# A change to a kernel

A Trainium2 kernel in raw Bass. Each change is traced through the code before it is run; then its result is given, and at the end why.

## The inputs

From the reference program:

~~~python
D_MODEL = 1024
BATCH = 1
SEQ = 256
DEPTH = 2
DEC_BATCH = 8
DEC_SEQ = 4
PAST_LEN = 256
PAGE_SIZE = 128
HEAD_DIM = 64
ATT_HEADS = 8
KV_HEADS = 4
GQA_GROUP = ATT_HEADS // KV_HEADS
ATT_WIDTH = ATT_HEADS * HEAD_DIM
KV_WIDTH = KV_HEADS * HEAD_DIM
MOBA_BLOCK = 256
MOBA_TOPK = 3
Q_BLOCK = 64
ROPE_THETA = 10000.0
HG_HEADS = 4
HG_DK = 64
HG_DV = 64
HG_WIDTH = HG_HEADS * HG_DV
HG_CHUNK = 64
CONV_CH = 256
CONV_W = 3
MIX_WIDTH = ATT_WIDTH + HG_WIDTH + CONV_CH
N_MEM = 256
XA_HEADS = 4
XA_HEAD_DIM = 64
XA_WIDTH = XA_HEADS * XA_HEAD_DIM
D_FF = 2816
FFN_CONV_W = 3
EPS = 1e-6
IN_SPLITS = (ATT_WIDTH, KV_WIDTH, KV_WIDTH, HG_HEADS * HG_DK, HG_HEADS * HG_DK,
             HG_HEADS * HG_DV, HG_HEADS * HG_DV, CONV_CH, CONV_CH, CONV_CH)
IN_WIDTH = ATT_WIDTH + 2 * KV_WIDTH + 2 * HG_HEADS * HG_DK + 2 * HG_HEADS * HG_DV + 3 * CONV_CH
kernel_name = 'moba_hgrn2_shortconv_hybrid_step'
~~~

The reference program's inputs, by name, type and shape:

~~~text
x_prompt: float32 [1, 256, 1024]
x_sample: float32 [8, 4, 1024]
cache_k: float32 [2, 20, 128, 4, 64]
cache_v: float32 [2, 20, 128, 4, 64]
cache_mem_k: float32 [2, 8, 256, 4, 64]
cache_mem_v: float32 [2, 8, 256, 4, 64]
state_hgrn: float32 [2, 8, 4, 64, 64]
state_conv: float32 [2, 8, 2, 256]
state_ffn: float32 [2, 8, 2, 5632]
page_table: int32 [8, 2]
mem_prompt: float32 [1, 256, 1024]
g_mix: float32 [2, 1024]
w_in: float32 [2, 1024, 2816]
w_out: float32 [2, 1024, 1024]
hg_lb_logits: float32 [2, 256]
hg_norm_g: float32 [2, 256]
conv_w: float32 [2, 3, 256]
g_xattn: float32 [2, 1024]
g_mem: float32 [2, 1024]
w_xq: float32 [2, 1024, 256]
w_mk: float32 [2, 1024, 256]
w_mv: float32 [2, 1024, 256]
w_xo: float32 [2, 256, 1024]
g_ffn: float32 [2, 1024]
w_up: float32 [2, 1024, 5632]
ffn_conv_w: float32 [2, 3, 5632]
w_down: float32 [2, 2816, 1024]
g_final: float32 [1024]
~~~

## The kernel

This version passes the check below. Parts that the changes do not touch are left out, as marked.

~~~python
from contextlib import ExitStack
import concourse.bass as bass
import numpy as np
from concourse import mybir
ALU = mybir.AluOpType
ACT = mybir.ActivationFunctionType
AX_X = mybir.AxisListType.X
F32 = mybir.dt.float32
I32 = mybir.dt.int32
P = 128
D_MODEL, SEQ, DEPTH = 1024, 256, 2
DEC_BATCH, DEC_SEQ, PAGE, N_PAGES = 8, 4, 128, 2
HD = 64
N_MEM = 256
D_FF = 2816
EPS = 1e-6
SCALE = HD ** -0.5
NS = DEC_BATCH * DEC_SEQ
N = SEQ + NS
KT_D = D_MODEL // P
FT = D_FF // P
# ... lines 22 to 37 left out
LEVELS = [1, 2, 4, 8, 16, 32, 64]
C_IDENT, C_PERM, C_ONES, C_BLK, C_COS, C_SIN = 0, 128, 256, 384, 512, 512 + N
# ... lines 40 to 42 left out
C_N = C_SEL + DEC_BATCH
M_LEVEL = {m: P + 64 * i for i, m in enumerate(LEVELS)}
M_N = P + 64 * len(LEVELS)
def constants():
# ... lines 47 to 73 left out
    for h in LEVELS:
        c = np.arange(64)[None, :]
        s = np.arange(P)[:, None]
        m[:, M_LEVEL[h]:M_LEVEL[h] + 64] = (s // (2 * h) == c // h) & (s % (2 * h) < h)
    return f, m
# ... lines 79 to 187 stand in the diff
    for m in range(8):
        a("D", "down", m)
# ... lines 190 to 215 stand in the diff
    banks = Banks()
    with ExitStack() as ctx:
        def sb(name, *shape, dt=F32):
            return ctx.enter_context(nc.sbuf_tensor(name, list(shape), dt))
        def sem(name):
            return ctx.enter_context(nc.semaphore(name))
        ps = ctx.enter_context(nc.psum_tensor("banks", [P, 8, 512], F32))
        con = sb("con", P, C_N)
        mask = sb("mask", P, M_N, dt=I32)
        pages = sb("pages", 1, DEC_BATCH * N_PAGES, dt=I32)
        X = sb("X", P, KT_D, N)
        XG = sb("XG", P, KT_D, N)
        acc = sb("acc", P, N)
        sqr = sb("sqr", P, N)
        ring = sb("ring", P, SLOTS, 2048)
        rawk = sb("rawk", P, 2, 2, 256)
        keysT = sb("keysT", P, 2, DEC_BATCH, 256)
# ... lines 233 to 235 left out
        mv = sb("mv", P, 2, 256)
        mix = sb("mix", P, KT_D, N)
        par = sb("par", P, DEPTH * R_LAYER + 8)
        fpar = sb("fpar", P, DEPTH * 3, 2 * FT)
# ... lines 240 to 242 left out
        small = sb("small", P, 96)
# ... lines 244 to 247 left out
        def ph(*shape, parts=P):
            n = int(np.prod(shape))
            v = phase[0:parts, used[0]:used[0] + n]
            used[0] += n
            assert used[0] <= 18600, used[0]
            if len(shape) > 1:
                names = "abcd"[:len(shape)]
                v = v.rearrange(f"p ({' '.join(names)}) -> p {' '.join(names)}", **dict(zip(names, shape)))
            return v
# ... lines 257 to 262 left out
        hf = ph(2, N)
        hq = ph(2, N)
        hk = ph(2, N)
        hi = ph(2, N)
# ... lines 267 to 274 left out
        cb = ph(2, N)
# ... lines 276 to 295 left out
        used[0] = 0
        yrow = ph(3, D_MODEL)
# ... lines 298 to 306 stand in the diff
        ident = con[:, C_IDENT:C_IDENT + P]
        perm = con[:, C_PERM:C_PERM + P]
        ones = con[:, C_ONES:C_ONES + P]
        blk = con[:, C_BLK:C_BLK + P]
# ... lines 311 to 317 stand in the diff
        s0_in = sem("s0_in")
        cstate_in = sem("cstate_in")
        ustate_in = sem("ustate_in")
# ... lines 321 to 327 stand in the diff
            "mem_scaled", "lb_d", "lb_exp", "lb_ready", "y_tile")}
        block = ctx.enter_context(nc.Block())
        dma_count = {}
        total = [0] * SLOTS
        for l in range(DEPTH):
# ... lines 333 to 341 left out
        def wait_emptied(eng, l, step, *args):
            who, count = banks.before[banks.of[l, step, args]]
            eng.wait_ge(emptied[who], count)
        def bank(l, step, *args):
            return ps[:, banks.of[l, step, args] % 8, :]
        def last_use(l, n):
# ... lines 348 to 352 left out
            if kind == "xo":
                return fill_no(l, "xo", 7)
            if kind == "up":
                return fill_no(l, "up", i // 2 * 2 + 1, i % 2)
            if kind == "down":
# ... lines 358 to 382 stand in the diff
                    slot = ring[:, g % SLOTS]
                    if g >= SLOTS:
                        sp.wait_ge(filled, last_use(*divmod(g - SLOTS, len(CHUNKS))))
                    got = loaded[g % SLOTS]
                    def load(src, dst=slot.rearrange("p (k c) -> p k c", c=256)):
                        sp.dma_start(dst, src).then_inc(got, 16)
# ... lines 389 to 420 left out
        def _(pool):
# ... lines 422 to 438 left out
            def layer_loads(l):
# ... lines 440 to 447 left out
                for g in range(UG):
                    src = a["state_ffn"][l].rearrange("b w f -> (b w) f")[:, g * UJ * P:(g + 1) * UJ * P]
                    pool.dma_start(ustr[16 * g:16 * g + 16], src).then_inc(ustate_in, 16)
# ... lines 451 to 455 left out
            for l, step, args, who in banks.steps:
# ... lines 457 to 478 left out
                elif (step, args) == ("in", ("hg", 1)):
                    pe_done(pool, l, "in", "hg", 1)
                    for k in range(KT_D):
# ... lines 482 to 488 stand in the diff
                    wait_emptied(pool, l, "turn_mk", 1)
# ... lines 490 to 495 stand in the diff
                            con[0:NS, C_SEL:C_SEL + 8].unsqueeze(2).broadcast_to([NS, 8, HD]), ALU.mult)
                    last.then_inc(s["vexp_ready"], 1)
                elif step == "turn_past":
# ... lines 499 to 502 left out
                elif step == "cstate_out":
                    wait_emptied(pool, l, "cstate_out")
                    store(conv_prompt[l, 0], cvo[0:2])
                    store(conv_sample[l].rearrange("b w c -> (b w) c"), cvo[2:18])
                elif step == "sq":
                    p = args[0]
                    if p:
                        pe_done(pool, l, "ss", 0)
# ... lines 511 to 516 stand in the diff
                        dst = qs[rows_i].rearrange("p (b x) -> p b x", x=144)[:, :, 8 * i:8 * i + 8]
                        g_.tensor_copy(dst.rearrange("p b (g s) -> p b g s", g=2), src)
# ... lines 519 to 521 left out
                elif (step, args) == ("so", (1,)):
                    pe_done(pool, l, "so", 1)
                    for b in range(DEC_BATCH):
                        src = a["cache_mem_v"][l, b].rearrange("(t p) h d -> p t (h d)", p=P)
                        pool.dma_start(vals[:, b], src).then_inc(vals_in, 16)
                elif step == "hstate":
# ... lines 528 to 534 stand in the diff
                elif step == "yq":
                    pe_done(pool, l, "ss", 1)
                    g_.memset(qs, 0.0)
                    wait_emptied(pool, l, "xq", 1)
# ... lines 539 to 546 left out
                elif step == "up":
# ... lines 548 to 550 left out
                    if (i, ab) == (0, 0):
                        pe_done(pool, l, "ssq", 2)
                        pool.wait_ge(stored, 16 * (l * STORES_LAYER + STORES_MIXER))
                        wait_emptied(pool, l, "ustate_in", 1)
                    if i >= 2:
                        pool.wait_ge(s["h_tile"], FT * l + i - 1)
# ... lines 557 to 561 left out
                    wait_emptied(pool, l, "up", i, ab)
# ... lines 563 to 576 left out
                    store(y_sample.rearrange("b s d -> (b s) d"), yrow[0:NS, 2])
            pool.wait_ge(stored, 16 * (DEPTH * STORES_LAYER + 2))
# ... lines 579 to 585 stand in the diff
            def guess(src_ready, count):
                ac(ln[:], vv[:], ACT.Ln)
                act.drain()
# ... lines 589 to 614 stand in the diff
                    wait_emptied(act, l, step, *args)
                    guess(None, 0)
                elif step == "gates":
                    if l:
                        act.wait_ge(stored, 16 * l * STORES_LAYER)
                    wait_emptied(act, l, "in", "hf", 1)
                    ac(hf, e1, ACT.Sigmoid)
                    ac(hk, e1, ACT.Sigmoid, scale=-1.0)
                    wait_emptied(act, l, "in", "hq", 1)
                    ac(hq, e2, ACT.Sigmoid).then_inc(s["sigmoids"], 1)
                elif (step, args) == ("in", ("hg", 1)):
                    wait_emptied(act, l, "in", "hg", 1)
                    act.wait_ge(s["gates_ready"], l + 1)
                    ac(e1, hgs, ACT.Sigmoid).then_inc(s["silu_gate_in"], 1)
# ... lines 629 to 639 left out
                elif step == "mv":
                    if l and args[0] == 0:
                        act.wait_ge(stored, 16 * l * STORES_LAYER)
                    take(l, step, args, mv[:, args[0]], bank(l, step, *args)[:, 0:256]).then_inc(emptied["A"], 1)
                elif step == "turn_mk":
                    take(l, step, args, mko[:, args[0]], bank(l, step, *args)[:, 0:256]).then_inc(emptied["A"], 1)
                elif step in ("turn_past", "turn_cmem"):
                    src = bank(l, step, *args).rearrange("p (k m) -> p k m", k=2)
                    take(l, step, args, keysT[:, :, args[0]], src).then_inc(emptied["A"], 1)
# ... lines 649 to 654 left out
                elif step == "as":
# ... lines 656 to 658 left out
                    ac(prob[:, i, 0:P], prob[:, i, 0:P], ACT.Exp, bias=small[:, c + 4:c + 5], scale=SCALE,
                       accum_out=small[:, c + 8:c + 9])
                    ac(prob[:, i, P:384], prob[:, i, P:384], ACT.Exp, bias=small[:, c + 5:c + 6], scale=SCALE,
                       accum_out=small[:, c + 9:c + 10]).then_inc(s["att_exp"], 1)
# ... lines 663 to 669 left out
                elif step == "ss":
                    act.wait_ge(s["s_max"], 2 * l + args[0] + 1)
                    ac(probs, probs, ACT.Exp, bias=small[:, 49:50], scale=SCALE,
                       accum_out=small[:, 50:51]).then_inc(s["s_exp"], 1)
# ... lines 674 to 694 left out
                elif step == "ys":
                    act.wait_ge(s["y_max"], l + 1)
                    ac(probs[:, 0:256], bank(l, "ys")[:, 0:256], ACT.Exp, bias=small[:, 53:54], scale=SCALE,
                       accum_out=small[:, 54:55]).then_inc(emptied["A"], 1)
                elif step == "xs":
# ... lines 700 to 704 left out
                    for q in (0, 1):
                        last = ac(prob[:, h % 2, 256 * q:256 * q + 256], bank(l, "xs", h)[:, 256 * q:256 * q + 256],
                                  ACT.Exp, bias=small[:, c + 2 + q:c + 3 + q], scale=SCALE,
                                  accum_out=small[:, c + 4 + q:c + 5 + q])
# ... lines 709 to 727 left out
                elif step == "up":
# ... lines 729 to 734 left out
                    ac(yab[i % 2][ab][:, 0:304], uab[i % 2][ab][:, 0:304], ACT.Identity,
                       scale=fpar[:, 3 * l, c:c + 1]).then_inc(s["u_c0"], 1)
                elif step == "gate":
                    i = args[0]
                    act.wait_ge(s["u_ya"], FT * l + i + 1)
                    ac(sil[i % 2][:, 0:304], yab[i % 2][0][:, 0:304], ACT.Silu).then_inc(s["u_silu"], 1)
# ... lines 741 to 745 left out
                elif step == "y":
                    t, h = args
                    n = P if t < 2 else NS
                    if (t, h) == (0, 0):
                        act.wait_ge(stored, 16 * DEPTH * STORES_LAYER)
                    take(l, step, args, yrow[0:n, t, 512 * h:512 * h + 512], bank(l, step, t, h)[0:n]).then_inc(emptied["A"], 1)
        @block.tensor
        def _(pe):
# ... lines 754 to 761 left out
            def xg(l, stage, k):
                pe.wait_ge(s["xg_tile"], 24 * l + 8 * stage + k + 1)
# ... lines 764 to 772 left out
            fill = -1
            for l, step, args, who in banks.steps:
                if who == "op":
                    continue
                fill += 1
                if fill >= 8:
                    w_, count = banks.before[fill - 8]
# ... lines 780 to 792 stand in the diff
                elif step == "turn_mem":
                    k = args[0]
                    pe.wait_ge(s["mem_scaled"], 1)
                    for t in (0, 1):
                        last = tr(o[:, P * t:P * t + P], memin[:, t, P * k:P * k + P], ident[:])
                elif step == "ssq":
                    pe.wait_ge(s["sumsq"], 3 * l + args[0] + 1 if l < DEPTH else 3 * DEPTH + 1)
                    last = mm(o[:, 0:N], ones, acc[:], start=True, stop=True)
                elif step == "in":
                    part, m = args
# ... lines 803 to 813 left out
                elif step in ("turn_hi", "turn_k", "turn_v", "turn_ke"):
# ... lines 815 to 817 left out
                    if step == "turn_hi":
                        wait_emptied(pe, l, "in", "hi", 1)
# ... lines 820 to 907 left out
                elif step in ("diag", "diag_s"):
# ... lines 909 to 911 left out
                    for t in (0, 1) if step == "diag" else (2,):
                        for p in (0, 1):
                            n, c = (P, slice(P * t, P * t + P)) if t < 2 else (NS, slice(SEQ, N))
                            at = P * (2 * t + p) if t < 2 else NS * p
                            last = mm(o[0:n, at:at + n], hk[r, p, c], hq[r, p, c], start=True, stop=True)
                elif step == "level":
# ... lines 918 to 920 left out
                    for t in (0, 1, 2) if m < DEC_SEQ else (0, 1):
                        for p in (0, 1):
                            n, c = (P, slice(P * t, P * t + P)) if t < 2 else (NS, slice(SEQ, N))
                            at = 64 * (2 * t + p) if t < 2 else 256 + NS // 2 * p
# ... lines 925 to 974 left out
                elif step == "ys":
                    pe.wait_ge(s["y_q"], l + 1)
                    wait_emptied(pe, l, "turn_cmem", 7)
# ... lines 978 to 981 left out
                elif step == "xs":
                    h = args[0]
                    wait_emptied(pe, l, "xq", 1)
# ... lines 985 to 993 left out
                elif step == "xov":
                    p = args[0]
                    wait_emptied(pe, l, "xt", 2 * p + 1)
# ... lines 997 to 1004 left out
                elif step == "yo":
                    p = args[0]
                    wait_emptied(pe, l, "yt")
# ... lines 1008 to 1012 left out
                elif step == "xo":
                    m = args[0]
                    chunk(l, "xo", 0)
                    g = l * len(CHUNKS) + index["xo", 0]
                    w = ring[:, g % SLOTS].rearrange("p (k c) -> p k c", k=2)
                    wait_emptied(pe, l, "yo", 1)
                    for k in (0, 1):
                        last = mm(o[:, 0:N], w[:, k, P * m:P * m + P], mix[:, k], start=k == 0, stop=k == 1)
                elif step == "up":
                    i, ab = args
                    last = project(o, chunk(l, "up", i // 2 * 2 + ab), slice(P * (i % 2), P * (i % 2) + P), l, 2)
                elif step == "down":
                    m = args[0]
                    for c3, (k0, k1) in enumerate(DOWN_K):
                        w = chunk(l, "down", m // 2 * 3 + c3)
                        pe.wait_ge(s["h_tile"], FT * l + k1)
                        for k in range(k0, k1):
                            last = mm(o[:, 0:N], w[:, k - k0, P * (m % 2):P * (m % 2) + P], hT[:, k], start=k == 0, stop=k == FT - 1)
                elif step == "ustate_out":
                    pe.wait_ge(s["u_last"], 2 * FT * (l + 1))
# ... lines 1033 to 1046 left out
        def _(dve):
# ... lines 1048 to 1050 left out
            def put(l, step, *args):
                dve.wait_ge(filled, fill_no(l, step, *args))
                return bank(l, step, *args)
# ... lines 1054 to 1062 stand in the diff
                        last.then_inc(s["sumsq"], 1)
            def residual(l, step, m):
                b_ = put(l, step, m)
                v.tensor_tensor(X[:, m], X[:, m], b_[:, 0:N], ALU.add).then_inc(emptied["D"], 1)
                squares(m, 0)
            def newton(r, x, t):
                v.tensor_tensor(t, r, r, ALU.mult)
                drain()
                v.tensor_tensor(t, t, x, ALU.mult)
                drain()
                v.tensor_scalar(t, t, -0.5, 1.5, ALU.mult, ALU.add)
                drain()
                v.tensor_tensor(r, r, t, ALU.mult)
                drain()
            def rms(l, step, arg, width):
                b_ = put(l, step, arg)
                drain()
                v.tensor_scalar(vv[:], b_[:, 0:N], 1.0 / width, EPS, ALU.mult, ALU.add).then_inc(emptied["D"], 1)
                guesses[0] += 1
                dve.wait_ge(s["rms_guess"], guesses[0])
                newton(Rn[:], vv[:], sqr[:])
            def softmax_scale(rows_, c, tiles):
                pass
            def sampled(x):
# ... lines 1087 to 1123 stand in the diff
                    squares(k, 0)
                elif step == "ssq":
                    if l and l < DEPTH and args[0] == 0:
# ... lines 1127 to 1135 left out
                elif step == "in":
                    part, m = args
# ... lines 1138 to 1140 left out
                    if part == "ch":
                        v.tensor_tensor(sqr[:], b_[:, 0:N], Rn[:], ALU.mult).then_inc(emptied["D"], 1)
                        drain()
                        v.tensor_tensor(uc[:, m, 2:258], sqr[:, 0:SEQ], yc[:, m, 0:SEQ], ALU.mult)
                        v.tensor_tensor(padded(uc[:, m])[:, :, 2:6], sampled(sqr[:, SEQ:N]), sampled(yc[:, m, SEQ:N]), ALU.mult)
                        drain()
                    else:
                        v.tensor_tensor(dst[part][:, m, 0:N], b_[:, 0:N], Rn[:], ALU.mult).then_inc(emptied["D"], 1)
# ... lines 1149 to 1154 stand in the diff
                    drain()
                    v.tensor_tensor(x, x, sqr[:], ALU.add).then_inc(s["roped"], 1)
                    drain()
                elif step == "gates":
                    dve.wait_ge(s["sigmoids"], l + 1)
# ... lines 1160 to 1164 left out
                    v.tensor_tensor(hq, hq, e2, ALU.mult).then_inc(s["gates_ready"], 1)
# ... lines 1166 to 1190 left out
                elif step == "as":
# ... lines 1192 to 1196 left out
                    v.tensor_tensor(prob[:, i, 0:384], b_[:, 0:384], con[:, C_MASKA:C_MASKA + 384], ALU.add).then_inc(emptied["D"], 1)
# ... lines 1198 to 1212 left out
                elif step == "ss":
# ... lines 1214 to 1217 left out
                    v.tensor_tensor(probs[:, 256:N], b_[:, 256:N], con[:, C_MASKS:C_MASKS + NS], ALU.add).then_inc(emptied["D"], 1)
# ... lines 1219 to 1222 left out
                elif step == "snorm":
                    dve.wait_ge(s["s_exp"], 2 * l + args[0] + 1)
                    v.reciprocal(small[:, 51:52], small[:, 50:51])
                    drain()
                    v.tensor_scalar(probs, probs, small[:, 51:52], None, ALU.mult).then_inc(s["s_p"], 1)
                elif step == "diag":
                    i = args[0]
# ... lines 1230 to 1235 stand in the diff
                    i = args[0]
                    b_ = put(l, step, i)
                    v.copy_predicated(scs[0:NS, i], mask[0:NS, 0:NS].unsqueeze(1).broadcast_to([NS, 2, NS]),
                                      b_[0:NS, 0:2 * NS].rearrange("p (x c) -> p x c", x=2)).then_inc(emptied["D"], 1)
                    if i:
                        v.tensor_tensor(hq, hq, hf, ALU.mult).then_inc(s["h_level"], 1)
# ... lines 1242 to 1274 left out
                    v.tensor_copy(sc[:, args[0], 4:6], b_[:, 0:256].rearrange("p (x c) -> p x c", x=2)).then_inc(emptied["D"], 1)
                elif step == "hstate_s":
# ... lines 1277 to 1283 left out
                    v.tensor_tensor(newS[:, k], newS[:, k], b_.rearrange("p (b v) -> p b v", b=8), ALU.add).then_inc(emptied["D"], 1)
                elif step == "ho":
                    k = args[0]
                    b_ = put(l, step, k)
                    v.tensor_copy(e2[:, k], b_[:, 0:N]).then_inc(emptied["D"], 1)
                    drain()
                    v.tensor_tensor(hi[:, k], e2[:, k], e2[:, k], ALU.mult).then_inc(s["h_square"], 1)
                elif step == "hn":
                    k = args[0]
                    if k == 0:
                        dve.wait_ge(s["silu_gate_in"], l + 1)
# ... lines 1295 to 1303 left out
                elif step == "xq":
                    b_ = put(l, step, *args)
                    v.tensor_tensor(qT[:, args[0]], b_[:, 0:N], Rn[:], ALU.mult).then_inc(emptied["D"], 1)
                elif step == "ys":
                    b_ = put(l, step)
# ... lines 1309 to 1314 stand in the diff
                    v.tensor_scalar(probs[:, 0:256], probs[:, 0:256], small[:, 55:56], None, ALU.mult).then_inc(s["y_p"], 1)
                elif step == "xs":
                    h = args[0]
                    c = 60 + 8 * (h % 2)
                    b_ = put(l, step, h)
# ... lines 1320 to 1325 stand in the diff
                    for q in (0, 1):
                        t = prob[:, h % 2, 256 * q:256 * q + 256]
                        last = v.tensor_scalar(t, t, small[:, c + 6 + q:c + 7 + q], None, ALU.mult)
                    last.then_inc(s["x_p"], 1)
                elif step == "up":
# ... lines 1331 to 1333 left out
                    if i >= 2:
                        dve.wait_ge(s["u_c0"], 2 * FT * l + 2 * i + ab - 3)
                        dve.wait_ge(s["u_last"], 2 * FT * l + 2 * i + ab - 3)
                    v.tensor_tensor(u[:, 2:258], b_[:, 0:SEQ], Rn[:, 0:SEQ], ALU.mult)
                    v.tensor_tensor(padded(u)[:, :, 2:6], sampled(b_[:, SEQ:N]), sampled(Rn[:, SEQ:N]), ALU.mult).then_inc(emptied["D"], 1)
                elif step == "gate":
                    i = args[0]
                    dve.wait_ge(s["u_c0"], 2 * FT * l + 2 * i + 2)
# ... lines 1342 to 1350 left out
                    dve.wait_ge(s["u_silu"], FT * l + i + 1)
# ... lines 1352 to 1358 left out
def kernel(**inputs):
# ... lines 1360 to 1364 left out
    const_f, const_i = constants()
# ... lines 1366 to 1375 left out
~~~

## The check

Each version is built for the chip and then run in the instruction-level simulator with its race detector on. The run must end, and the outputs must be finite and agree with the reference within bounds. A version can fail by a data race, a semaphore race, a deadlock, NaN or inf, wrong values, a read of memory that it has not written, or a refusal by the build. The simulator fills memory that was never written with NaN and refuses most reads of bytes that still belong to an earlier tile.

## Change 1, to the kernel above

~~~diff
--- before.py
+++ after.py
@@ -79,109 +79,161 @@
 R_MIX, R_XATTN, R_MEM, R_FFN, R_LB, R_NORM, R_CONV = 0, 8, 16, 24, 32, 34, 36
 R_LAYER = 42
 R_FINAL = DEPTH * R_LAYER
-def layer_schedule():
+def layer_schedule(l):
     s = []
-    a = lambda who, step, *args: s.append((step, args, who))
+    def a(who, step, *args):
+        s.append((step, args, who))
+    def level(m):
+        a("D", "level", m, 0)
+        a("D", "level", m, 1)
+        a("op", "merge", m)
+    def scores(g):
+        a("D", "as", g, 0)
+        a("D", "as", g, 1)
+    def turn_probs(g):
+        a("op", "anorm", g)
+        a("A", "at", g, 0)
+        a("A", "at", g, 1)
+    first = l == 0
+    a("D", "in", "hf", 0)
+    a("D", "in", "hf", 1)
     a("D", "ssq", 0)
-    for m in (0, 1):
-        a("D", "in", "hf", m)
-    for m in (0, 1):
-        a("D", "in", "hq", m)
-    for m in (0, 1):
-        a("D", "in", "hi", m)
+    if first:
+        a("op", "bounds")
+    for b, (part, m) in enumerate([("hq", 0), ("hq", 1), ("hi", 0), ("hi", 1)]):
+        a("D", "in", part, m)
+        a("A", "turn_past", b)
     a("op", "gates")
-    for m in (0, 1):
-        a("D", "in", "k", m)
+    if first:
+        a("op", "mem_rms")
+    a("D", "in", "k", 0)
     for t in range(3):
         a("A", "turn_hi", t)
-    for m in (0, 1):
-        a("D", "in", "q0", m)
-    for m in (0, 1):
-        a("D", "rope", "k", m)
-    for m in (0, 1):
-        a("D", "in", "q1", m)
+    a("D", "in", "k", 1)
+    for i in (0, 1):
+        a("D", "diag", i)
+    for i in (0, 1):
+        a("D", "diag_s", i)
+    a("D", "in", "q0", 0)
+    a("A", "turn_past", 4)
+    a("D", "in", "q0", 1)
+    a("D", "rope", "k", 0)
+    a("D", "rope", "k", 1)
+    level(1)
+    a("D", "in", "q1", 0)
+    a("A", "turn_past", 5)
     for t in range(3):
         a("A", "turn_k", t)
-    for m in (0, 1):
-        a("D", "rope", "q", m)
-    for m in (0, 1):
-        a("D", "in", "v", m)
-    for m in (2, 3):
-        a("D", "rope", "q", m)
+    a("D", "in", "q1", 1)
+    a("D", "rope", "q", 0)
+    a("D", "rope", "q", 1)
+    level(2)
+    a("D", "in", "v", 0)
+    a("D", "rope", "q", 2)
+    a("A", "turn_past", 6)
+    a("D", "in", "v", 1)
+    a("D", "rope", "q", 3)
+    level(4)
     a("D", "cstate_in")
-    for m in (0, 1):
-        a("D", "in", "cc", m)
+    a("D", "in", "cc", 0)
     for t in range(3):
         a("A", "turn_v", t)
-    for m in (0, 1):
-        a("D", "in", "ch", m)
-    for m in (0, 1):
-        a("D", "in", "cb", m)
+    scores(0)
+    a("A", "turn_past", 7)
+    if first:
+        for k in range(KT_D // 2):
+            a("A", "turn_mem", k)
+    a("D", "in", "cc", 1)
+    level(8)
+    a("D", "in", "ch", 0)
+    turn_probs(0)
+    a("D", "in", "ch", 1)
+    scores(1)
+    a("A", "ao", 0)
+    if first:
+        for k in range(KT_D // 2, KT_D):
+            a("A", "turn_mem", k)
+    level(16)
+    a("D", "in", "cb", 0)
+    turn_probs(1)
+    a("D", "in", "cb", 1)
+    scores(2)
+    a("A", "ao", 1)
+    level(32)
+    a("D", "in", "hg", 0)
+    turn_probs(2)
+    a("D", "in", "hg", 1)
+    scores(3)
+    a("A", "ao", 2)
+    level(64)
     a("op", "conv")
-    for m in (0, 1):
-        a("D", "in", "hg", m)
-    fill = []
-    for m in (0, 1):
-        fill.append([("A", "mk", m)])
-    for t in (0, 1):
-        fill.append([("A", "mv", t)])
-    for t in (0, 1):
-        fill.append([("A", "turn_mk", t)])
-    for b in range(DEC_BATCH):
-        fill.append([("A", "turn_past", b)])
-    fill.append([("A", "cstate_out")])
-    fill.append([("A", "ustate_in", 0)])
-    fill.append([("A", "ustate_in", 1)])
-    for g in range(4):
-        fill += [[("D", "as", g, 0)], [("D", "as", g, 1)], [("op", "anorm", g)],
-                 [("A", "at", g, 0), ("A", "at", g, 1)], [("A", "ao", g)]]
-    for p in (0, 1):
-        fill += [[("op", "sq", p), ("D", "ss", p)], [("op", "snorm", p)], [("A", "st", p)], [("A", "so", p)]]
-    tree = [[("D", "diag", 0), ("D", "diag", 1), ("D", "diag_s", 0), ("D", "diag_s", 1)]]
-    for m in LEVELS:
-        one = [("D", "level", m, 0), ("D", "level", m, 1)]
-        one.append(("op", "merge", m))
-        tree.append(one)
-    tree.append([("D", "cross", 0), ("D", "cross", 1)])
-    tree.append([("op", "merge", P)])
-    tree += [[("A", "turn_ke", t)] for t in range(3)]
-    tree += [[("A", "hstate")], [("D", "hstate_s", 0)], [("D", "hstate_s", 1)],
-             [("D", "ho", 0)], [("D", "ho", 1)], [("D", "hn", 0)], [("D", "hn", 1)]]
-    step = len(fill) / len(tree)
-    done = 0
-    for i, t in enumerate(tree):
-        for x in t:
-            a(*x)
-        while done < min(len(fill), round((i + 1) * step)):
-            for x in fill[done]:
-                a(*x)
-            done += 1
+    a("A", "mk", 0)
+    turn_probs(3)
+    a("op", "sq", 0)
+    a("D", "ss", 0)
+    a("D", "cross", 0)
+    a("D", "cross", 1)
+    a("op", "merge", P)
+    a("A", "mk", 1)
+    a("A", "ao", 3)
+    a("op", "snorm", 0)
+    a("A", "st", 0)
+    for t in range(3):
+        a("A", "turn_ke", t)
+    a("D", "ho", 0)
+    a("D", "ho", 1)
+    a("A", "mv", 0)
+    a("op", "sq", 1)
+    a("D", "ss", 1)
+    a("D", "hn", 0)
+    a("D", "hn", 1)
+    a("A", "so", 0)
+    a("A", "mv", 1)
+    a("A", "hstate")
+    a("op", "snorm", 1)
+    a("A", "st", 1)
+    a("A", "turn_mk", 0)
+    a("A", "turn_mk", 1)
+    a("D", "hstate_s", 0)
+    a("D", "hstate_s", 1)
+    a("A", "so", 1)
     for m in range(8):
         a("D", "out", m)
+        a("A", "turn_cmem", m)
+        if m == 0:
+            a("A", "cstate_out")
+    a("D", "xq", 0)
+    a("D", "xq", 1)
     a("D", "ssq", 1)
-    for b in range(DEC_BATCH):
-        a("A", "turn_cmem", b)
-    for m in (0, 1):
-        a("D", "xq", m)
+    a("A", "ustate_in", 0)
     a("op", "yq")
-    a("A", "ys")
-    for h in range(4):
-        a("A", "xs", h)
-        if h:
-            a("A", "xt", h - 1)
-        if h == 2:
-            a("A", "xov", 0)
+    a("D", "xs", 0)
+    a("D", "xs", 1)
+    a("D", "ys")
+    a("A", "ustate_in", 1)
+    a("op", "xnorm", 0)
+    a("A", "xt", 0)
+    a("op", "xnorm", 1)
+    a("A", "xt", 1)
+    a("D", "xs", 2)
+    a("op", "ynorm")
+    a("A", "yt")
+    a("A", "xov", 0)
+    a("D", "xs", 3)
+    a("A", "yo", 0)
+    a("op", "xnorm", 2)
+    a("A", "xt", 2)
+    a("op", "xnorm", 3)
     a("A", "xt", 3)
-    a("A", "yt")
+    a("A", "yo", 1)
     a("A", "xov", 1)
-    a("A", "yo", 0)
-    a("A", "yo", 1)
     for m in range(8):
         a("D", "xo", m)
-    a("D", "ssq", 2)
     for i in range(FT):
         a("D", "up", i, 0)
         a("D", "up", i, 1)
+        if i == 0:
+            a("D", "ssq", 2)
         if i:
             a("op", "gate", i - 1)
     a("op", "gate", FT - 1)
@@ -190,26 +242,31 @@
         if m < 3:
             a("A", "ustate_out", m)
     return s
-PROLOGUE = ([("par", (), "D"), ("fpar", (), "D")] + [("turn_x", (k,), "D") for k in range(KT_D)]
-            + [("turn_mem", (k,), "A") for k in range(KT_D)])
+def emptied_order(steps):
+    out = []
+    for step in steps:
+        at = len(out)
+        if step[1] == "ssq" and step[0] < DEPTH:
+            while out[at - 1][1] in ("in", "xq", "up"):
+                at -= 1
+        out.insert(at, step)
+    return out
+PROLOGUE = [("turn_x", (k,), "D") for k in range(KT_D)] + [("par", (), "D"), ("fpar", (), "D")]
 EPILOGUE = [("ssq", (3,), "D")] + [("y", (t, h), "A") for t in range(3) for h in range(2)]
-SCHEDULE = layer_schedule()
 class Banks:
     def __init__(self):
-        self.of = {}
-        self.steps = []
-        fills = 0
-        emptied = {"A": 0, "D": 0}
-        self.before = []
-        for layer, steps in [(-1, PROLOGUE)] + [(l, SCHEDULE) for l in range(DEPTH)] + [(DEPTH, EPILOGUE)]:
-            for step, args, who in steps:
-                self.steps.append((layer, step, args, who))
-                if who == "op":
-                    continue
-                emptied[who] += 1
-                self.before.append((who, emptied[who]))
-                self.of[layer, step, args] = fills
-                fills += 1
+        self.steps = [(-1, *x) for x in PROLOGUE]
+        for l in range(DEPTH):
+            self.steps += [(l, *x) for x in layer_schedule(l)]
+        self.steps += [(DEPTH, *x) for x in EPILOGUE]
+        self.emptying_steps = emptied_order(self.steps)
+        fills = [x for x in self.steps if x[3] != "op"]
+        self.of = {x[:3]: n for n, x in enumerate(fills)}
+        emptied = {}
+        for who, steps in (("A", self.steps), ("D", self.emptying_steps)):
+            own = [x for x in steps if x[3] == who]
+            emptied.update({x[:3]: (who, n + 1) for n, x in enumerate(own)})
+        self.before = [emptied[x[:3]] for x in fills]
 def decoder_kernel(nc, a, out):
     (y_prompt, y_sample, k_prompt, v_prompt, k_sample, v_sample, hgrn_prompt, hgrn_sample,
      conv_prompt, conv_sample, ffn_prompt, ffn_sample, mem_k_prompt, mem_v_prompt) = out
@@ -298,9 +355,9 @@
         used[0] = 0
         xin = ph(2, D_MODEL)
         xsin = ph(D_MODEL, parts=NS)
-        memin = ph(2, D_MODEL)
         rows = ph(P, parts=DEPTH * R_LAYER + 8)
         frows = ph(DEPTH * 3, P, parts=2 * FT)
+        memin = mix[:].rearrange("p k n -> p (k n)")[:, 0:2 * D_MODEL].rearrange("p (t d) -> p t d", t=2)
         mg = XG[:, :, 0:N_MEM]
         vexp = XG[0:NS].rearrange("p k n -> p (k n)")[:, 0:2048].rearrange("p (h b v) -> p h b v", h=4, b=8)
         newS = sb("newS", P, 2, 8, HD)
@@ -311,7 +368,10 @@
         filled = sem("filled")
         emptied = {"A": sem("emptied_by_act"), "D": sem("emptied_by_dve")}
         loaded = [sem(f"loaded{i}") for i in range(SLOTS)]
-        first_loads = sem("first_loads")
+        x_in = sem("x_in")
+        par_in = sem("par_in")
+        fpar_in = sem("fpar_in")
+        con_in = sem("con_in")
         mem_in = sem("mem_in")
         rawk_in = [sem("rawk0_in"), sem("rawk1_in")]
         vals_in = sem("vals_in")
@@ -321,7 +381,7 @@
         pages_in = sem("pages_in")
         stored = sem("stored")
         s = {n: sem(n) for n in (
-            "x_tile", "sumsq", "xg_tile", "mg_ready", "rms_guess", "sigmoids", "gates_ready", "silu_gate_in",
+            "sumsq", "xg_tile", "mg_ready", "rms_guess", "sigmoids", "gates_ready", "silu_gate_in",
             "h_level", "roped", "conv_done", "att_max", "att_exp", "att_p", "s_q", "s_max", "s_exp", "s_p",
             "zeros", "vexp_ready", "h_square", "h_out", "news_ready", "y_q", "y_max", "y_p", "x_max", "x_p",
             "u_pads", "u_c0", "u_ya", "u_silu", "u_last", "h_tile", "mem_square", "mem_v", "mem_guess",
@@ -358,25 +418,12 @@
                 return fill_no(l, "down", i // 3 * 2 + 1)
             return fill_no(l, kind, 1)
         STORES_MIXER = 2 + 2 + 2 + 2 + 2 + 4
-        FIRST = 4 + 10 * DEPTH + 1
         STORES_LAYER = STORES_MIXER + 2 * UG
         @block.sync
         def _(sp):
-            sp.dma_start(con[:], a["const_f"]).then_inc(first_loads, 16)
-            for l in range(DEPTH):
-                for r, name, k in ((R_MIX, "g_mix", 8), (R_XATTN, "g_xattn", 8), (R_MEM, "g_mem", 8),
-                                   (R_FFN, "g_ffn", 8), (R_LB, "hg_lb_logits", 2), (R_NORM, "hg_norm_g", 2)):
-                    r0 = l * R_LAYER + r
-                    sp.dma_start(rows[r0:r0 + k], a[name][l].rearrange("(k p) -> k p", p=P)).then_inc(first_loads, 16)
-                r0 = l * R_LAYER + R_CONV
-                sp.dma_start(rows[r0:r0 + 6], a["conv_w"][l].rearrange("w (k p) -> (w k) p", p=P)).then_inc(first_loads, 16)
-                for w in range(3):
-                    sp.dma_start(frows[:, l * 3 + w], a["ffn_conv_w"][l, w].rearrange("(k p) -> k p", p=P)).then_inc(first_loads, 16)
-            sp.dma_start(rows[R_FINAL:R_FINAL + 8], a["g_final"].rearrange("(k p) -> k p", p=P)).then_inc(first_loads, 16)
-            sp.dma_start(xin, a["x_prompt"][0].rearrange("(t p) d -> p t d", p=P)).then_inc(first_loads, 16)
-            sp.dma_start(xsin, a["x_sample"].rearrange("b s d -> (b s) d")).then_inc(first_loads, 16)
-            sp.dma_start(memin, a["mem_prompt"][0].rearrange("(t p) d -> p t d", p=P)).then_inc(mem_in, 16)
-            sp.dma_start(mask[:], a["const_i"]).then_inc(first_loads, 16)
+            sp.dma_start(con[:, 0:C_BLK], a["const_f"][:, 0:C_BLK]).then_inc(x_in, 16)
+            sp.dma_start(xin[:, 0], a["x_prompt"][0, 0:P]).then_inc(x_in, 16)
+            sp.dma_start(xsin, a["x_sample"].rearrange("b s d -> (b s) d")).then_inc(x_in, 16)
             for l in range(DEPTH):
                 for n, (kind, i) in enumerate(CHUNKS):
                     g = l * len(CHUNKS) + n
@@ -482,7 +529,7 @@
                         c = l * R_LAYER + R_MEM + k
                         if l == 0 and k == 0:
                             wait_emptied(pool, -1, "par")
-                            wait_emptied(pool, -1, "turn_mem", KT_D - 1)
+                            wait_emptied(pool, 0, "turn_mem", KT_D - 1)
                         last = g_.tensor_scalar(mg[:, k], memT[:, k], par[:, c:c + 1], None, ALU.mult)
                     last.then_inc(s["mg_ready"], 1)
                 elif (step, args) == ("turn_mk", (1,)):
@@ -490,6 +537,8 @@
                     store(mem_k_prompt[l, 0].rearrange("(t p) h d -> p t (h d)", p=P), mko)
                     store(mem_v_prompt[l, 0].rearrange("(t p) h d -> p t (h d)", p=P), mv[:])
                     wait_emptied(pool, l, "turn_hi", 2)
+                    pool.wait_ge(con_in, 32)
+                    pool.drain()
                     for h in range(4):
                         last = g_.tensor_tensor(
                             vexp[:, h], vh[0:NS, 2, h * HD:(h + 1) * HD].unsqueeze(1).broadcast_to([NS, 8, HD]),
@@ -511,6 +560,7 @@
                     else:
                         pool.wait_ge(s["zeros"], l + 1)
                     pool.wait_ge(s["roped"], 6 * l + 6)
+                    pool.drain()
                     for i in (0, 1):
                         rows_i = slice(64 * i, 64 * i + 64)
                         src = qT[rows_i, 2 * p:2 * p + 2, SEQ:N].rearrange("p g (b s) -> p b g s", b=8)
@@ -528,7 +578,7 @@
                     wait_emptied(pool, l, "hstate")
                     for i in (0, 1):
                         store(hgrn_prompt[l, 0].rearrange("(k i) d v -> i d k v", k=2)[i], hsp[64 * i:64 * i + 64])
-                elif (step, args) == ("hn", (0,)):
+                elif (step, args) == ("hstate_s", (1,)):
                     wait_emptied(pool, l, "hstate_s", 1)
                     for h in range(4):
                         store(hgrn_sample[l][:, h].rearrange("b d v -> d b v"), newS[64 * (h % 2):64 * (h % 2) + 64, h // 2])
@@ -579,7 +629,20 @@
         @block.scalar
         def _(act):
             ac = nc.scalar.activation
-            x_tiles = [0]
+            act.dma_start(xin[:, 1], a["x_prompt"][0, P:SEQ]).then_inc(x_in, 16)
+            for l in range(DEPTH):
+                for r, name, k in ((R_MIX, "g_mix", 8), (R_XATTN, "g_xattn", 8), (R_MEM, "g_mem", 8),
+                                   (R_FFN, "g_ffn", 8), (R_LB, "hg_lb_logits", 2), (R_NORM, "hg_norm_g", 2)):
+                    r0 = l * R_LAYER + r
+                    act.dma_start(rows[r0:r0 + k], a[name][l].rearrange("(k p) -> k p", p=P)).then_inc(par_in, 16)
+                r0 = l * R_LAYER + R_CONV
+                act.dma_start(rows[r0:r0 + 6], a["conv_w"][l].rearrange("w (k p) -> (w k) p", p=P)).then_inc(par_in, 16)
+            act.dma_start(rows[R_FINAL:R_FINAL + 8], a["g_final"].rearrange("(k p) -> k p", p=P)).then_inc(par_in, 16)
+            for l in range(DEPTH):
+                act.dma_start(frows[:, 3 * l:3 * l + 3], a["ffn_conv_w"][l].rearrange("w (k p) -> k w p", p=P)).then_inc(fpar_in, 16)
+            act.dma_start(con[:, C_BLK:], a["const_f"][:, C_BLK:]).then_inc(con_in, 16)
+            act.dma_start(mask[:], a["const_i"]).then_inc(con_in, 16)
+            act.dma_start(memin, a["mem_prompt"][0].rearrange("(t p) d -> p t d", p=P)).then_inc(mem_in, 16)
             def take(l, step, args, dst, src):
                 act.wait_ge(filled, fill_no(l, step, *args))
                 return nc.scalar.copy(dst, src)
@@ -589,26 +652,32 @@
                 ac(Rn[:], ln[:], ACT.Exp, scale=-0.5).then_inc(s["rms_guess"], 1)
             def gained(l, stage):
                 for k in range(KT_D):
-                    act.wait_ge(s["x_tile"], 24 * l + 8 * stage + k + 1)
+                    if l == 0 and stage == 0:
+                        wait_emptied(act, -1, "turn_x", k)
+                    else:
+                        before = (l, ("", "out", "xo")[stage]) if stage else (l - 1, "down")
+                        wait_emptied(act, *before, k)
                     c = l * R_LAYER + (R_MIX, R_XATTN, R_FFN)[stage] + k
                     ac(XG[:, k], X[:, k], ACT.Identity, scale=par[:, c:c + 1]).then_inc(s["xg_tile"], 1)
-            act.wait_ge(mem_in, 16)
-            junk = XG[:].rearrange("p k n -> p (k n)")[:, 0:D_MODEL]
-            for t in (0, 1):
-                last = ac(junk, memin[:, t], ACT.Square, accum_out=small[:, 80 + t:81 + t])
-                if t == 0:
+            for l, step, args, who in banks.emptying_steps:
+                if step == "par":
+                    wait_emptied(act, l, "par")
+                    gained(0, 0)
+                elif step == "bounds":
+                    act.wait_ge(s["lb_d"], 1)
+                    ac(small[:, 8:12], small[:, 4:8], ACT.Exp).then_inc(s["lb_exp"], 1)
+                elif step == "mem_rms":
+                    act.wait_ge(mem_in, 16)
+                    junk = keysT[:].rearrange("p k b n -> p (k b n)")
                     act.drain()
-            last.then_inc(s["mem_square"], 1)
-            act.wait_ge(s["mem_v"], 1)
-            ac(small[:, 84:86], small[:, 82:84], ACT.Ln)
-            act.drain()
-            ac(small[:, 86:88], small[:, 84:86], ACT.Exp, scale=-0.5).then_inc(s["mem_guess"], 1)
-            act.wait_ge(s["lb_d"], 1)
-            ac(small[:, 8:12], small[:, 4:8], ACT.Exp).then_inc(s["lb_exp"], 1)
-            for l, step, args, who in banks.steps:
-                if (step, args) == ("turn_x", (7,)):
+                    for t in (0, 1):
+                        last = ac(junk[:, 3072:4096], memin[:, t], ACT.Square, accum_out=small[:, 80 + t:81 + t])
+                        act.drain()
+                    last.then_inc(s["mem_square"], 1)
+                    act.wait_ge(s["mem_v"], 1)
+                    ac(small[:, 84:86], small[:, 82:84], ACT.Ln)
                     act.drain()
-                    gained(0, 0)
+                    ac(small[:, 86:88], small[:, 84:86], ACT.Exp, scale=-0.5).then_inc(s["mem_guess"], 1)
                 elif step == "turn_mem":
                     take(l, step, args, memT[:, args[0]], bank(l, step, *args)[:, 0:N_MEM]).then_inc(emptied["A"], 1)
                 elif step == "ssq" or step == "hn":
@@ -780,13 +849,15 @@
                     pe.wait_ge(emptied[w_], count)
                 o = ps[:, fill % 8, :]
                 if step == "par":
-                    pe.wait_ge(first_loads, 16 * FIRST)
+                    pe.wait_ge(par_in, 16 * (7 * DEPTH + 1))
                     last = tr(o[:, 0:R_FINAL + 8], rows, ident[0:R_FINAL + 8, 0:R_FINAL + 8])
                 elif step == "fpar":
+                    pe.wait_ge(fpar_in, 16 * DEPTH)
                     for r in range(DEPTH * 3):
                         last = tr(o[:, 2 * FT * r:2 * FT * (r + 1)], frows[:, r], ident[0:2 * FT, 0:2 * FT])
                 elif step == "turn_x":
                     k = args[0]
+                    pe.wait_ge(x_in, 64)
                     for t in (0, 1):
                         tr(o[:, P * t:P * t + P], xin[:, t, P * k:P * k + P], ident[:])
                     last = tr(o[:, SEQ:N], xsin[0:NS, P * k:P * k + P], ident[0:NS, 0:NS])
@@ -1054,9 +1125,9 @@
             def squares(k, stage):
                 drain()
                 if k == 0:
-                    v.tensor_tensor(acc[:], X[:, k], X[:, k], ALU.mult).then_inc(s["x_tile"], 1)
+                    v.tensor_tensor(acc[:], X[:, k], X[:, k], ALU.mult)
                 else:
-                    v.tensor_tensor(sqr[:], X[:, k], X[:, k], ALU.mult).then_inc(s["x_tile"], 1)
+                    v.tensor_tensor(sqr[:], X[:, k], X[:, k], ALU.mult)
                     drain()
                     last = v.tensor_tensor(acc[:], acc[:], sqr[:], ALU.add)
                     if k == KT_D - 1:
@@ -1087,37 +1158,41 @@
                 return x.rearrange("p (b s) -> p b s", b=8)
             def padded(x, at=258):
                 return x[:, at:at + 48].rearrange("p (b x) -> p b x", x=6)
-            par_b = put(-1, "par")
-            v.tensor_copy(par[:], par_b[:, 0:R_FINAL + 8]).then_inc(emptied["D"], 1)
-            b_ = put(-1, "fpar")
-            v.tensor_copy(fpar[:].rearrange("p a b -> p (a b)"), b_[:, 0:DEPTH * 3 * 2 * FT]).then_inc(emptied["D"], 1)
-            drain()
-            l0 = par[:, R_LB:R_LB + 2]
-            l1 = par[:, R_LAYER + R_LB:R_LAYER + R_LB + 2]
-            v.tensor_tensor(small[:, 12:14], l0, l1, ALU.max)
-            drain()
-            v.tensor_tensor(small[:, 4:6], l0, small[:, 12:14], ALU.subtract)
-            v.tensor_tensor(small[:, 6:8], l1, small[:, 12:14], ALU.subtract).then_inc(s["lb_d"], 1)
-            dve.wait_ge(s["mem_square"], 1)
-            v.tensor_scalar(small[:, 82:84], small[:, 80:82], 1.0 / D_MODEL, EPS, ALU.mult, ALU.add).then_inc(s["mem_v"], 1)
-            dve.wait_ge(s["mem_guess"], 1)
-            drain()
-            newton(small[:, 86:88], small[:, 82:84], small[:, 88:90])
-            for t in (0, 1):
-                last = v.tensor_scalar(memin[:, t], memin[:, t], small[:, 86 + t:87 + t], None, ALU.mult)
-            last.then_inc(s["mem_scaled"], 1)
-            dve.wait_ge(s["lb_exp"], 1)
-            v.tensor_tensor(small[:, 12:14], small[:, 8:10], small[:, 10:12], ALU.add)
-            drain()
-            v.reciprocal(small[:, 14:16], small[:, 12:14])
-            drain()
-            v.tensor_tensor(l1, small[:, 10:12], small[:, 14:16], ALU.mult)
-            v.memset(l0, 0.0)
-            drain()
-            v.memset(small[:, 0:2], 1.0)
-            v.tensor_scalar(small[:, 2:4], l1, -1.0, 1.0, ALU.mult, ALU.add)
-            for l, step, args, who in banks.steps:
-                if step == "turn_x":
+            for l, step, args, who in banks.emptying_steps:
+                if step == "par":
+                    v.tensor_copy(par[:], put(l, step)[:, 0:R_FINAL + 8]).then_inc(emptied["D"], 1)
+                elif step == "fpar":
+                    v.tensor_copy(fpar[:].rearrange("p a b -> p (a b)"),
+                                  put(l, step)[:, 0:DEPTH * 3 * 2 * FT]).then_inc(emptied["D"], 1)
+                elif step == "bounds":
+                    drain()
+                    l0 = par[:, R_LB:R_LB + 2]
+                    l1 = par[:, R_LAYER + R_LB:R_LAYER + R_LB + 2]
+                    v.tensor_tensor(small[:, 12:14], l0, l1, ALU.max)
+                    drain()
+                    v.tensor_tensor(small[:, 4:6], l0, small[:, 12:14], ALU.subtract)
+                    v.tensor_tensor(small[:, 6:8], l1, small[:, 12:14], ALU.subtract).then_inc(s["lb_d"], 1)
+                    dve.wait_ge(s["lb_exp"], 1)
+                    v.tensor_tensor(small[:, 12:14], small[:, 8:10], small[:, 10:12], ALU.add)
+                    drain()
+                    v.reciprocal(small[:, 14:16], small[:, 12:14])
+                    drain()
+                    v.tensor_tensor(l1, small[:, 10:12], small[:, 14:16], ALU.mult)
+                    v.memset(l0, 0.0)
+                    drain()
+                    v.memset(small[:, 0:2], 1.0)
+                    v.tensor_scalar(small[:, 2:4], l1, -1.0, 1.0, ALU.mult, ALU.add)
+                    drain()
+                elif step == "mem_rms":
+                    dve.wait_ge(s["mem_square"], 1)
+                    v.tensor_scalar(small[:, 82:84], small[:, 80:82], 1.0 / D_MODEL, EPS, ALU.mult, ALU.add).then_inc(s["mem_v"], 1)
+                    dve.wait_ge(s["mem_guess"], 1)
+                    drain()
+                    newton(small[:, 86:88], small[:, 82:84], small[:, 88:90])
+                    for t in (0, 1):
+                        last = v.tensor_scalar(memin[:, t], memin[:, t], small[:, 86 + t:87 + t], None, ALU.mult)
+                    last.then_inc(s["mem_scaled"], 1)
+                elif step == "turn_x":
                     k = args[0]
                     b_ = put(l, step, k)
                     v.tensor_copy(X[:, k], b_[:, 0:N]).then_inc(emptied["D"], 1)
@@ -1149,6 +1224,7 @@
                 elif step == "rope":
                     kind, m = args
                     x = kT[:, m] if kind == "k" else qT[:, m]
+                    dve.wait_ge(con_in, 32)
                     b_ = put(l, step, *args)
                     v.tensor_tensor(sqr[:], b_[:, 0:N], con[:, C_SIN:C_SIN + N], ALU.mult).then_inc(emptied["D"], 1)
                     v.tensor_tensor(x, x, con[:, C_COS:C_COS + N], ALU.mult)
@@ -1230,6 +1306,7 @@
                     b_ = put(l, step, i)
                     if i == 0:
                         dve.wait_ge(s["zeros"], l + 1)
+                        dve.wait_ge(con_in, 32)
                     v.copy_predicated(sc[:, i, 0:4], mask[:, 0:P].unsqueeze(1).broadcast_to([P, 4, P]),
                                       b_.rearrange("p (x c) -> p x c", x=4)).then_inc(emptied["D"], 1)
                 elif step == "diag_s":
@@ -1309,6 +1386,7 @@
                     v.tensor_reduce(small[:, 52:53], b_[:, 0:256], AX_X, ALU.max)
                     drain()
                     v.tensor_scalar(small[:, 53:54], small[:, 52:53], -SCALE, None, ALU.mult).then_inc(s["y_max"], 1)
+                elif step == "ynorm":
                     wait_emptied(dve, l, "ys")
                     v.reciprocal(small[:, 55:56], small[:, 54:55])
                     drain()
@@ -1320,6 +1398,9 @@
                     v.tensor_reduce(small[:, c:c + 2], b_.rearrange("p (q m) -> p q m", q=2), AX_X, ALU.max)
                     drain()
                     v.tensor_scalar(small[:, c + 2:c + 4], small[:, c:c + 2], -SCALE, None, ALU.mult).then_inc(s["x_max"], 1)
+                elif step == "xnorm":
+                    h = args[0]
+                    c = 60 + 8 * (h % 2)
                     wait_emptied(dve, l, "xs", h)
                     v.reciprocal(small[:, c + 6:c + 8], small[:, c + 4:c + 6])
                     drain()
~~~

### Trace

1. The diff in order:
   - `layer_schedule(l)`: order rewritten. `rope`, `diag`, `level` and `as` are interleaved. `bounds`, `mem_rms`, `ynorm` and `xnorm` are new "op" steps. `ys` and `xs` go from "A" to "D".
   - `emptied_order`, `PROLOGUE`, `Banks`: `ssq` moves ahead of neighbouring `in`/`xq`/`up` in the emptying order; counts per owner are recomputed.
   - `memin` moves into `mix`; `first_loads` becomes `x_in`, `par_in`, `fpar_in`, `con_in`; `x_tile` goes.
   - Sync loads: three remain ahead of the chunks. ACT now issues the others.
   - Pool: a `con_in` wait, drains, and the `hgrn_sample` store moved to `hstate_s` 1.
   - ACT: `gained` waits on `emptied`; `bounds`, `mem_rms` become branches; junk moves to `keysT`.
   - PE: waits `par_in`, `fpar_in`, `x_in`.
   - DVE: prologue becomes branches; `con_in` waits; the second halves of `ys` and `xs` become `ynorm` and `xnorm`.

2. Load counts. `x_in` gets `con[:, 0:C_BLK]`, `xin[:, 0]`, `xsin` from sync and `xin[:, 1]` from ACT: 4 × 16 = 64, and PE waits for 64. `par_in`: 6 + 1 per layer, twice, plus `g_final` = 15; the wait is 16 × (7 × 2 + 1) = 240. `fpar_in`: 2 loads, 32. `con_in`: 2 loads, 32. Every wait is for the full total, which the Trainium skill's DMA page gives as the only value that means all data landed.

3. Does anything read constants before they land? `ident`, `perm` and `ones` are columns 0 to 383, covered by `x_in`. `rope` and `diag` wait on `con_in` 32 in DVE; later DVE reads follow those waits. The pool's `vexp` multiply has its own wait. Closed for the printed reads.

4. `memin` in `mix`: 2 × 1024 = 2048 floats of 8 × 288 = 2304. Does `ao` 0 overwrite memory rows that `turn_mem` still needs? `turn_mem` 4..7 read columns 512..1023 and 1536..2047, which touch `mix` tiles 1 to 3 and 5 to 7. If `ao` 0 fills tile 0, columns 0..287, these do not meet; `turn_mem` 0..3 come before it in the PE order. The `ao` destination is among the left-out lines, so this stays conditional.

5. `junk[:, 3072:4096]` in `keysT` `[2, 8, 256]`: 3072 = 2048 + 4 × 256, so k = 1, b = 4..7. At `mem_rms` only `turn_past` 0..3 have run, writing b = 0..3. `turn_past` 4 follows on ACT itself, after drains. No overlap.

6. The `x_tile` removal. `gained` now waits for the count of `turn_x` k, `out` k, `xo` k or `down` k. In `residual` the increment sits on the instruction that writes `X[:, m]`, and `turn_x` has `v.tensor_copy(X[:, k], ...)` with the same increment. Thus the write is finished when the count arrives. `par` itself is covered by `wait_emptied(act, l, "par")`.

7. `emptied_order` at layer 0. PE fills `hf` 0, `hf` 1, `ssq` 0. DVE empties `ssq` 0 first, then `hf` 0 and 1, which need `Rn`. At `ssq` 1 the moves pass `xq` 1 and `xq` 0 and stop at `turn_cmem` 7. At `ssq` 2 they pass two `up` steps. D counts are taken from this same order, which DVE walks; ACT's own relative order is untouched. Consistent.

8. The owner change. `Banks` takes `own = [x for x in steps if x[3] == who]`, so with `a("D", "xs", 0)`, `a("D", "xs", 1)`, `a("D", "ys")` each of these adds one expected increment of `emptied["D"]`. Which engine increments for them? ACT's `ys` branch is outside the diff and reads `ac(probs[:, 0:256], bank(l, "ys")[:, 0:256], ACT.Exp, ... ).then_inc(emptied["A"], 1)`. DVE's `ys` branch is `put`, `tensor_reduce`, `drain`, and a `tensor_scalar` with `.then_inc(s["y_max"], 1)`. DVE's `xs` branch ends in `.then_inc(s["x_max"], 1)`. Neither touches `emptied["D"]`. The increment at the end of ACT's `xs` is left out; the old schedule declared that step "A", and the diff leaves the line alone.

9. Run DVE through layer 0 here. Let d be the D count after `xq` 1, all of whose predecessors DVE itself incremented. Expected counts: `xs` 0 is d + 1, `xs` 1 is d + 2, `ys` is d + 3. DVE runs `xs` 0, `xs` 1, `ys` and leaves the semaphore at d. The next DVE step is `xnorm` 0: `wait_emptied(dve, l, "xs", h)` looks up `("D", d + 1)` and waits for `emptied["D"]` ≥ d + 1. The only later printed D increments come from DVE steps such as `xo` 0, behind this wait in DVE's own stream.

10. Could another engine supply the missing count? ACT finishes its exponentials after `x_max` and `y_max`, but the printed `ys` increment goes to `emptied["A"]`, leaving that semaphore ahead. Even if the unseen `xs` line were to increment D, `ynorm` would still need d + 3 with `ys` adding nothing. So DVE waits on itself on every schedule.

11. Does the surplus on "A" cause a race first? `xs` 0, `xs` 1 and `ys` push A three ahead, so `ustate_in` 1 looks emptied early. Its users are pool's `up` wait, behind `ssq` 2, and the PE fill eight later, well beyond `xt` 0. `xt` 0 needs probabilities scaled by `xnorm` 0, which never finishes. Neither is reached.

12. Weighing. The loads, the `memin` overlay and the reordering show no certain fault. The mismatch of owner and increment at `xs` and `ys` is certain, in layer 0, before any output is complete. The forecast is that DVE stops at `xnorm` 0 and the remaining engines stall behind it.

Verdict before the run: it deadlocks (chance of passing: 3 in 100).

### Result

The version deadlocked.

~~~text
DeadlockException: Deadlock detected!
simulate(): machine quiescent with 16 timeline(s) still parked — deadlock:
  Core 0: DVE waits for an instruction of its own.
  Core 0: DVE is stuck at I-8525 (Reciprocal, kernel.py:1405): emptied_by_dve (Sem102) is 87 and must be >= 88. DVE I-8557 (TensorTensor, kernel.py:1137) would add 1, but comes 25 instructions after this wait, on the same engine; 199 more instructions would add to it.
  Core 0: PL is stuck at I-866 (EventSemaphore, just before kernel.py:609): filled (Sem100) is 152 and must be >= 174. PE I-4417 (Matmult, kernel.py:1064) would add 1, but comes 3 instructions after I-4414, where PE is stuck; 290 more instructions would add to it.
  Core 0: ACT is stuck at I-2375 (Te
~~~

## Trying a fix

Steps 8 and 9 found it: `emptied_by_dve` stays 87 where `xnorm` 0 needs 88. `xs` 0 to 3 and `ys` must be owned by "A". Beyond it, `xov` 1 now follows `yo` 1, so `xo`'s old wait no longer covers it; `xo` must wait for `xov` 1.

~~~diff
--- before.py
+++ after.py
@@ -208,7 +208,7 @@
     a("A", "ustate_in", 0)
     a("op", "yq")
-    a("D", "xs", 0)
-    a("D", "xs", 1)
-    a("D", "ys")
+    a("A", "xs", 0)
+    a("A", "xs", 1)
+    a("A", "ys")
     a("A", "ustate_in", 1)
     a("op", "xnorm", 0)
@@ -216,9 +216,9 @@
     a("op", "xnorm", 1)
     a("A", "xt", 1)
-    a("D", "xs", 2)
+    a("A", "xs", 2)
     a("op", "ynorm")
     a("A", "yt")
     a("A", "xov", 0)
-    a("D", "xs", 3)
+    a("A", "xs", 3)
     a("A", "yo", 0)
     a("op", "xnorm", 2)
@@ -1087,5 +1087,5 @@
                     g = l * len(CHUNKS) + index["xo", 0]
                     w = ring[:, g % SLOTS].rearrange("p (k c) -> p k c", k=2)
-                    wait_emptied(pe, l, "yo", 1)
+                    wait_emptied(pe, l, "xov", 1)
                     for k in (0, 1):
                         last = mm(o[:, 0:N], w[:, k, P * m:P * m + P], mix[:, k], start=k == 0, stop=k == 1)
~~~

With owner "A", `xnorm` and `ynorm` wait on increments that ACT makes in its own order, and no count on either semaphore is missing. The count of `xov` 1 is above that of `yo` 1, so `xo` still waits for both and adds no cycle. The risk is another wait in left-out lines that relied on the old order, hidden so far because layer 0 never finished; the printed branches show none. Chance of passing: 77 in 100.

The patched version passed the check.

The run confirms that the patched version passes the check; it was not run on a chip. The owner hunks cure the deadlock and keep the new order. No run tested the `xo` hunk alone, so it is not proven; it rests on `xov` filling `mix`, whose left-out destination the try did not state. It gives up starting `xo` 0 between the emptyings of `yo` 1 and `xov` 1. Putting `xov` 1 back ahead of `yo` 1 in the schedule would also close that gap; this was not run.

## Why change 1 failed

The rule, from `own = [x for x in steps if x[3] == who]`: a step's owner must name the semaphore that the step's instruction raises. Before the change `xs` and `ys` were declared "A", as ACT's printed `ys` line needs; the end of its `xs` is left out, and the pass of the patched version bears out "A" there. A wait cannot be met by an increment behind it in its own stream. A chip would hang too (not run): the Trainium skill's page on hangs names unsatisfiable semaphore waits, and VectorE's queue is strict FIFO.

The trace in hindsight. The forecast was right. Steps 8 and 9 decided it.

Step 10 errs in taking from "`ynorm` would still need d + 3 with `ys` adding nothing" that this wait could not be met. `xs` 2 also stands before `ynorm`, so under its supposition `xs` 0, 1 and 2 would bring the count to d + 3 and that wait could be met. The conclusion survives: even then `xnorm` 3 would need d + 5, and `xs` 0 to 3 would bring only d + 4. The message shows the count still at d, 87, so the wait that was not met is the first one, at `xnorm` 0.

Step 11's "push A three ahead" rests on that same unseen line; the pass of the patched version supports it. Step 4's `ao` destination was also left out; the patched version keeps that layout and passes.

Step 12's "the reordering show no certain fault" passed over a gap. The old schedule put `xov` 1 before `yo` 0 and `yo` 1, so `xo`'s wait for `yo` 1 covered it; the new order puts it after both. PE's `xo` reads `mix`, which `xov` likely fills (its destination is left out). The gap did not cause the reported deadlock, which stops DVE and PE before `xo`, and no run showed it as a failure.

To carry over. When a schedule table derives semaphore thresholds from an owner field, check every step whose owner changes against the semaphore that its instruction raises.
